# A change to a kernel

A Trainium2 kernel in raw Bass. Each change is traced through the code before it is run; then its result is given, and at the end why.

## The inputs

From the reference program:

~~~python
D_MODEL = 1024
BATCH = 1
SEQ = 512
DEPTH = 2
GRID_W = 64
CTX_LEN = 256
EXPAND = 2
D_INNER = EXPAND * D_MODEL
HG_HEAD_DIM = 128
HG_HEADS = D_INNER // HG_HEAD_DIM
HG_STREAMS = 5
FT_GROUPS = 8
FT_GROUP_DIM = D_INNER // FT_GROUPS
CHUNK = 64
N_MIXERS = 2
N_HGRN = (DEPTH + 1) // 2
N_FOURIER = DEPTH // 2
EPS = 1e-6
DEPTH_2 = 1
N_META = 16
D_RNN = 1024
N_RNN_HEADS = 4
RNN_HEAD_DIM = D_RNN // N_RNN_HEADS
RNN_CONV_WIDTH = 4
RG_LRU_C = 8.0
D_CONV = 1024
CONV_WIDTH = 31
D_FF = 2816
FFN_RESIDUAL_WEIGHT = 0.5
IN_SIZES = (D_RNN, D_RNN, D_CONV, D_CONV, D_MODEL, D_MODEL)
IN_TOTAL = sum(IN_SIZES)
IN_SPLITS = tuple(int(v) for v in np.cumsum(IN_SIZES)[:-1])
_drawn_inputs = setup_inputs
def setup_inputs(seed=0):
    out = dict(first_inputs(seed))
    for name, value in second_inputs(seed + 1).items():
        if name != "x":
            out[name + "_2"] = value
    return out
def setup_inputs(seed=0):
    import zlib
    import numpy as np
    out = dict(_drawn_inputs(seed))
    spreads = {}
    factors = {'ctx': 7.924,
     'c_ctx': 8.0,
     'ada_b': 4.779,
     'norm_g': 3.14,
     'hg_lb_logits': 6.511,
     'hg_norm_g': 4.358,
     'ffn1_norm_2': 6.461,
     'mix_norm_2': 6.388,
     'b_in_2': 9.824,
     'rnn_conv_b_2': 12.127,
     'rg_b_a_2': 61.123,
     'rg_b_x_2': 49.451,
     'conv_dw_b_2': 64.0,
     'conv_ln_g_2': 61.368,
     'conv_ln_b_2': 200.0,
     'conv_b_proj_2': 200.0,
     'ffn2_norm_2': 21.987,
     'final_norm_2': 21.067}
    for name, (base, spread) in spreads.items():
        noise = np.random.default_rng([zlib.crc32(name.encode()), seed]).standard_normal(out[name].shape)
        drawn = base * np.exp(spread * noise) if base else spread * noise
        out[name] = __import__('jax').numpy.asarray(drawn.astype(out[name].dtype))
    for name, factor in factors.items():
        out[name] = (out[name] * factor).astype(out[name].dtype)
    return out
~~~

## The kernel

This version passes the check below. Parts that the changes do not touch are left out, as marked.

~~~python
from contextlib import ExitStack
import numpy as np
import concourse.bass as bass
from concourse import mybir
F32 = mybir.dt.float32
F32R = mybir.dt.float32r
I32 = mybir.dt.int32
ALU = mybir.AluOpType
ACT = mybir.ActivationFunctionType
ds = bass.ds
P = 128
D = 1024
KD = D // P
E = 2048
HEADS = E // P
T = 512
TT = T // P
TC = 256
CT = TC // P
TA = TC + T
AT = TA // P
GROUPS = 8
META = 16
TM = META + T
HALF = TM // 2
DFF = 2816
FT = DFF // P
FF_GROUPS = (8, 8, 6)
DW = 31
RW = 4
EPS = 1e-6
LEVELS = 7
BLK = KD * P
BF = 258
# ... lines 35 to 39 left out
VEC = {}
# ... lines 41 to 44 left out
NVEC = _at
PER = {"head": 25, "mix": 80}
ORDER = ((0, 1, 2, 3, 4), (1, 0, 5, 4, 3))
class Own:
    def __init__(self, eng, sem):
        self.eng, self.sem, self.base, self.i, self.per, self.n = eng, sem, 0, 0, 0, 0
    def mark(self, instruction):
        instruction.then_inc(self.sem, 1)
        self.n += 1
    def wait(self):
        self.eng.wait_ge(self.sem, self.i * self.per + self.base + self.n)
    def link(self, instruction):
        self.mark(instruction)
        self.wait()
    def enter(self, i, per):
        self.base += self.n
        self.n, self.i, self.per = 0, i, per
    def leave(self, trips):
        assert self.n == self.per, f"{self.sem.name}: {self.n} signals an iteration, not {self.per}"
        self.base += trips * self.per
        self.n, self.i, self.per = 0, 0, 0
class Region:
    def __init__(self, nc, start):
        self.nc, self.at, self.start = nc, start, start
    def take(self, name, shape, dt=F32):
        size = int(np.prod(shape[1:])) * 4
        tensor = self.nc.alloc_sbuf_tensor_at(name, shape, dt, offset=self.at)
        self.at += (size + 31) // 32 * 32
        return tensor
    def over(self):
        return Region(self.nc, self.at)
def halves(ap):
    return ap.rearrange("p (a b) -> p a b", a=2)
def program(nc, wts, x_in, ctx_in, meta_in, vec_in, mask_in, ident_in, dft_in, chan_in, out):
    nblocks = wts.shape[0]
    with ExitStack() as top:
        def sem(name):
            return top.enter_context(nc.semaphore(name))
# ... lines 83 to 98 left out
        lbt = g.take("lbt", [P, 6, 2 * HEADS])
# ... lines 100 to 112 left out
        f_st = h.take("f_st", [P, 2, TA])
        v_st = h.take("v_st", [P, TA])
        z_st = h.take("z_st", [P, T])
        z_cur = h.take("z_cur", [P, T])
        Q = h.take("Q", [P, 2, T])
        K = h.take("K", [P, 2, TA])
        ksum = h.take("ksum", [P, T])
        f_tree = h.take("f_tree", [P, 2, TA])
        V = h.take("V", [P, AT, P])
        KT = h.take("KT", [P, 4, P])
        ST = h.take("ST", [P, TT, P])
# ... lines 124 to 166 left out
        ps = top.enter_context(nc.psum_tensor("ps", [P, 8, T], F32))
        w_loaded = [sem(f"w_loaded{s}") for s in range(2)]
        hi_ready = [sem(f"hi_ready{s}") for s in range(2)]
        lo_ready = [sem(f"lo_ready{s}") for s in range(2)]
        w_used = [sem(f"w_used{s}") for s in range(2)]
        phase_over = sem("phase_over")
        vec_in_s, x_in_s, xc_in_s, const_in_s, dft_in_s, chan_in_s, x1_in_s, meta_in_s, out_s = [
            sem(n) for n in ("vec_loaded", "x_loaded", "ctx_loaded", "const_loaded", "dft_loaded",
                             "chan_loaded", "x1_loaded", "meta_loaded", "out_stored")]
        ident_in_s = sem("ident_loaded")
        consts_set = sem("consts_set")
        small = {e: sem(f"small_{e}") for e in ("act", "dve")}
        own_s = {e: sem(f"own_{e}") for e in ("act", "dve")}
        ada_done = sem("ada_done")
        acc_free = sem("acc_free")
        pe_scan, act_scan, dve_scan = sem("pe_scan"), sem("act_scan"), sem("dve_scan")
        PE_SCAN, ACT_SCAN, DVE_SCAN = 18, 8, 14
        def residual_sems(tag):
            return {k: sem(f"{tag}_{k}") for k in ("res", "sq", "add")}
        def norm_sems(tag):
            return {k: sem(f"{tag}_{k}") for k in ("sum", "mean", "root", "tmp", "hi", "lo")}
        N0, N0C, N1, NFIN, NF1, NMIX, NF2, NOUT = [
            norm_sems(t) for t in ("n0", "n0c", "n1", "nfin", "nf1", "nmix", "nf2", "nout")]
        R0, R0C, RC, RF, RA, RD1, RM, RD2 = [
            residual_sems(t) for t in ("r0", "r0c", "rc", "rf", "ra", "rd1", "rm", "rd2")]
        ada_c = sem("ada_c")
        ft_acc, pe_ft, act_ft, dve_ft = sem("ft_acc"), sem("pe_ft"), sem("act_ft"), sem("dve_ft")
        dft_split = {e: sem(f"dft_split_{e}") for e in ("act", "dve")}
        ffn = {t: {k: sem(f"{t}_{k}") for k in ("gate", "up", "hi", "lo")}
               for t in ("f1a", "f1b", "f1c", "f2a", "f2b", "f2c")}
        RP = {t: residual_sems(t) for t in ("f1a", "f1b", "f2a", "f2b")}
        mx_acc, mx_act, mx_dve = sem("mx_acc"), sem("mx_act"), sem("mx_dve")
        ln_pe, ln_act, ln_dve = sem("ln_pe"), sem("ln_act"), sem("ln_dve")
        mg_dve, mg_act = sem("mg_dve"), sem("mg_act")
        def col(name, j, n=1):
            return vec[:, ds(VEC[name] + j, n)]
        def row(t, j):
            return t[:, j] if isinstance(j, int) else t[:, ds(j, 1)].rearrange("p a n -> p (a n)")
        def rate(j):
            return rgc[:, 6:8].rearrange("p a k -> p (a k)")[:, ds(j, 1)]
        class Stream:
            def __init__(self):
                self.base, self.i, self.per = 0, 0, 0
            def enter(self, i, per):
                self.i, self.per = i, per
            def leave(self, trips):
                self.base += trips * self.per
                self.i = self.per = 0
            def slot(self, k):
                return k % 2, self.i * (self.per // 2) + (self.base // 2 + k // 2)
            def wait_done(self, eng, k):
                s, use = self.slot(k)
                eng.wait_ge(w_used[s], use + 2)
        block = top.enter_context(nc.Block())
        @block.sync
        def _(sp):
            with sp.Fori(0, nblocks // 2) as i:
                for s in range(2):
                    sp.wait_ge(lo_ready[s], i + 1)
                    sp.dma_start(w_raw[:, s], wts[ds(i * 2 + s, 1)].rearrange("a p n -> p (a n)")
                                 ).then_inc(w_loaded[s], 16)
        @block.gpsimd
# ... lines 229 to 244 left out
        def _(pe):
            st = Stream()
            over = [0]
            def phase_end():
                over[0] += 1
                pe.drain().then_inc(phase_over, 1)
                pe.wait_ge(phase_over, 3 * over[0])
            def three(outs, whi, wlo, xhi, xlo, start, stop):
                for n, (w, x) in enumerate(((whi, xhi), (whi, xlo), (wlo, xhi))):
                    for o, xp in zip(outs, x):
                        last = nc.tensor.matmul(o, w, xp, start=start and n == 0,
                                                stop=stop and n == 2)
                return last
            def take(k):
                s, use = st.slot(k)
                pe.wait_ge(lo_ready[s], use + 2)
                return s
            def tiles(s, outs, xs, ks, start, stop, first=0):
                for n, k in enumerate(ks):
                    c = slice((first + n) * P, (first + n + 1) * P)
                    last = three(outs, w_hi[:, s, c], w_lo[:, s, c], *xs(k),
                                 start=start and n == 0, stop=stop and n == len(ks) - 1)
                return last
            def whole(hi, lo, a=0, b=T):
                return lambda k: ([hi[:, k, a:b]], [lo[:, k, a:b]])
            def halved(hi, lo):
                return lambda k: ([hi[:, k, 0:HALF], hi[:, k, HALF:TM]],
                                  [lo[:, k, 0:HALF], lo[:, k, HALF:TM]])
            def bank2(b):
                return [ps[:, b, 0:HALF], ps[:, b + 1, 0:HALF]]
            def mean(N, n, src):
                pe.wait_ge(N["sum"], 1)
                if n == TM:
                    for q in range(2):
                        last = nc.tensor.matmul(ps[:, 6 + q, 0:HALF], ones_d[:], src[:, q * HALF:(q + 1) * HALF],
                                                start=True, stop=True)
                else:
                    last = nc.tensor.matmul(ps[:, 6, 0:n], ones_d[:], src[:, 0:n], start=True, stop=True)
                last.then_inc(N["mean"], 1)
            pe.sem_inc(w_used[0], 1)
            pe.sem_inc(w_used[1], 1)
            pe.wait_ge(consts_set, 4)
            with pe.Fori(0, KD) as i:
                st.enter(i, 2)
                for k in range(2):
                    s = take(k)
                    o = ps[:, 7, ds(i * 4 + 2 * k, 2)]
                    tiles(s, [o], whole(c_hi, c_lo, 0, 2), range(KD), True, True).then_inc(w_used[s], 1)
            st.leave(KD)
            mean(N0, T, st_sum[:, 0])
            pe.wait_ge(N0["root"], 1)
            mean(N0C, TC, st_sum[:, 1])
            pe.wait_ge(N0C["lo"], KD)
            pe.wait_ge(ident_in_s, 16)
            phase_end()
            def tile(t):
                return slice(t * P, (t + 1) * P)
            def halves_of(ap, n, half):
                return ap.rearrange("p (m h n) -> p m h n", h=2, n=n)[:, :, half]
            def pe_head(i, j):
                def free(k):
                    pe.wait_ge(acc_free, i * 6 + (k + 1))
                def project(k, part):
                    if i is None:
# ... lines 309 to 318 left out
                    elif part == "c":
                        tiles(k % 2, [ps[:, c, 0:TC]], whole(hc_hi, hc_lo, 0, TC), range(8), True, True
                              ).then_inc(w_used[k % 2], 1)
                    else:
                        s = take(k)
                        free(k)
                        tiles(s, [ps[:, c, 0:2]], whole(c_hi, c_lo, 0, 2), range(8), True, True
                              ).then_inc(w_used[s], 1)
                def dve(n):
                    pe.wait_ge(dve_scan, j * DVE_SCAN + n)
                def act(n):
                    pe.wait_ge(act_scan, j * ACT_SCAN + n)
                def turn_v(ts):
                    if j is None:
                        return
                    if len(ts) == TT:
                        pe.wait_ge(acc_free, j * 6 + 6)
                    else:
                        act(1)
                    for n, t in enumerate(ts):
                        last = nc.tensor.transpose(ps[:, 6, tile(n)], v_st[:, tile(t)], ident[:])
                    last.then_inc(pe_scan, 1)
                def diagonal():
                    if j is None:
                        return
                    dve(1)
                    for t in range(TT):
                        last = nc.tensor.matmul(ps[:, 4, tile(t)], ksum[:, tile(t)], q_st[:, tile(t)],
                                                start=True, stop=True)
                    last.then_inc(pe_scan, 1)
                def level(l):
                    if j is None:
                        return
                    dve(1 + l)
                    for t in range(TT):
                        for d in range(2):
                            last = nc.tensor.matmul(
                                halves_of(ps[:, 5 - l % 2, tile(t)], 2 ** l, 1 - d),
                                K[:, d, tile(CT + t)], halves_of(Q[:, d, tile(t)], 2 ** l, 1 - d),
                                start=True, stop=True)
                    last.then_inc(pe_scan, 1)
                def steps(g_):
                    return [(n, d) for n in range(2 * g_, min(2 * g_ + 2, 5)) for d in range(2)]
                def turn_k(g_):
                    if j is None:
                        return
                    dve(8)
                    act(2 + g_)
                    for x, (n, d) in enumerate(steps(g_)):
                        last = nc.tensor.transpose(ps[:, 6, tile(x)], K[:, d, tile(ORDER[d][n])], ident[:])
                    last.then_inc(pe_scan, 1)
                def outer(g_):
                    if j is None:
                        return
                    act(3 + g_)
                    dve((8, 9, 10)[g_])
                    for x, (n, d) in enumerate(steps(g_)):
                        last = nc.tensor.matmul(ps[:, 4 + g_ % 2, tile(x)], KT[:, x], V[:, ORDER[d][n]],
                                                start=True, stop=True)
                    last.then_inc(pe_scan, 1)
                def output():
                    if j is None:
                        return
                    dve(12)
                    for t in range(TT):
                        o = ps[:, 7, tile(t)]
                        nc.tensor.matmul(o, V[:, CT + t], ST[:, t], start=True, stop=False)
                        nc.tensor.matmul(o, states[:, 1 + t, 0], Q[:, 0, tile(t)], start=False, stop=False)
                        last = nc.tensor.matmul(o, states[:, 4 - t, 1], Q[:, 1, tile(t)], start=False, stop=True)
                    last.then_inc(pe_scan, 1)
                def norm():
                    if j is None:
                        return
                    act(6)
                    nc.tensor.matmul(ps[:, 5], ones_h[:], osq[:], start=True, stop=True).then_inc(pe_scan, 1)
# ... lines 394 to 401 left out
            st.leave(1)
            with pe.Fori(0, HEADS - 1) as j:
                st.enter(j, 6)
                pe_head(j + 1, j)
            st.leave(HEADS - 1)
            pe_head(None, HEADS - 1)
            pe.wait_ge(dve_scan, HEADS * DVE_SCAN)
            phase_end()
            with pe.Fori(0, KD) as i:
# ... lines 411 to 428 left out
                def project(k):
                    if i is None:
                        return
                    s = take(k)
                    pe.wait_ge(ft_acc, i * 4 + (k + 1))
                    tiles(s, [ps[:, k % 2]], whole(g_hi, g_lo), range(8), True, True).then_inc(w_used[s], 1)
                def turn():
                    if j is None:
                        return
                    pe.wait_ge(ft_acc, j * 4 + 4)
                    pe.wait_ge(dve_ft, j * 8 + 1)
                    for a in range(2):
                        for t in range(TT):
                            last = nc.tensor.transpose(ps[:, 4 + a, tile(t)], u_st[:, a, tile(t)], ident[:])
                    last.then_inc(pe_ft, 1)
                def over_tokens(a):
                    if j is None:
                        return
                    pe.wait_ge(dve_ft, j * 8 + (2 + a))
                    for t in range(TT):
                        last = three([ps[:, 6 + a]], u_hi[:, a, tile(t)], u_lo[:, a, tile(t)],
                                     [F_hi[:, t]], [F_lo[:, t]], t == 0, t == TT - 1)
                    last.then_inc(pe_ft, 1)
                def over_channels(m_):
                    if j is None:
                        return
                    pe.wait_ge(dve_ft, j * 8 + 5)
                    for part, c0, n in ((0, 0, BF), (1, 256, 256)):
                        for kk in range(2):
                            last = three([ps[:, 4 + 2 * m_ + part, 0:n]], C_hi[:, part, kk, m_],
                                         C_lo[:, part, kk, m_], [p_hi[:, kk, c0:c0 + n]],
                                         [p_lo[:, kk, c0:c0 + n]], kk == 0, kk == 1)
                    last.then_inc(pe_ft, 1)
# ... lines 462 to 472 left out
            def residual(R, trips, nb, xs, n, nk=KD):
                with pe.Fori(0, trips) as i:
                    st.enter(i, 2 * nb)
                    for a in range(2):
                        o = bank2(2 * a) if n == TM else [ps[:, 2 * a]]
                        for q in range(nb):
                            s = take(a * nb + q)
                            if q == 0:
                                pe.wait_ge(R["res"], i * 2 + (a + 1))
                            tiles(s, o, xs, range(q * KD, q * KD + nk), q == 0, q == nb - 1
                                  ).then_inc(w_used[s], 1)
                st.leave(trips)
# ... lines 485 to 488 left out
            def feed_forward(tags, N, last_tag, n):
# ... lines 490 to 492 left out
                for tag, count in zip(tags, FF_GROUPS):
                    S = ffn[tag]
# ... lines 495 to 503 left out
                    R = RP.get(tag, last_tag)
# ... lines 505 to 553 left out
        def _(act):
# ... lines 555 to 558 left out
            def phase_end():
                over[0] += 1
                act.drain().then_inc(phase_over, 1)
                act.wait_ge(phase_over, 3 * over[0])
            def cut(k):
                s, use = st.slot(k)
                act.wait_ge(w_loaded[s], use * 16 + 16)
                act.wait_ge(w_used[s], use + 1)
                run(w_hi[:, s], w_raw[:, s], ACT.Copy).then_inc(hi_ready[s], 1)
            def after(k):
                st.wait_done(act, k)
                cut(k + 2)
            def root(N, acc, rt_):
                act.wait_ge(N["mean"], 1)
                run(rt_, acc, ACT.Sqrt, bias=eps[:]).then_inc(N["root"], 1)
            def norm_hi(N, hi, tmp, shift):
                for k in range(KD):
                    act.wait_ge(N["tmp"], k + 1)
                    run(hi(k), tmp(k), ACT.Identity, bias=shift(k)).then_inc(N["hi"], 1)
            def squares(R, src, sq):
                for k in range(KD):
                    if k:
                        act.wait_ge(R["add"], k)
                    run(sq, src(k), ACT.Square).then_inc(R["sq"], 1)
            def square_one(R, m_, src, sq, credit):
                act.wait_ge(R["res"], m_ + (1 + credit))
                act.wait_ge(R["add"], m_ + 2)
                run(sq, src, ACT.Square).then_inc(R["sq"], 1)
            for sem_ in (acc_free, ada_c, ft_acc, mx_acc):
                act.sem_inc(sem_, 2)
            for tag in ffn:
                act.sem_inc(ffn[tag]["gate"], 1)
            act.wait_ge(vec_in_s, 16)
            run(csil[:], vec[:, VEC["c"]:VEC["c"] + 2 * KD].rearrange("p (k n) -> p k n", n=2), ACT.Silu
                ).then_inc(small["act"], 1)
            act.wait_ge(small["act"], 1)
            run(c_hi[:], csil[:], ACT.Copy).then_inc(small["act"], 1)
            act.wait_ge(consts_set, 2)
            run(lbt[:, 1:3], lbt[:, 1:3], ACT.Exp).then_inc(small["act"], 1)
            act.wait_ge(consts_set, 3)
            run(rgc[:, 1], rgc[:, 0], ACT.Exp, scale=-1.0).then_inc(small["act"], 1)
# ... lines 600 to 604 left out
            act.wait_ge(R0["add"], KD)
            squares(R0C, lambda k: xc[:, k], st_sq[:, 0:TC])
            with act.Fori(0, KD) as i:
                st.enter(i, 2)
# ... lines 609 to 614 left out
            act.wait_ge(N0["lo"], KD)
            root(N0C, ps[:, 6, 0:TC], st_sq[:, 0:TC])
            norm_hi(N0C, lambda k: hc_hi[:, k], lambda k: st_tmp[:, k % 2, 0:TC], lambda k: ada0[:, k, 1:2])
            phase_end()
            def act_head(i, j):
                def pe(n):
                    act.wait_ge(pe_scan, j * PE_SCAN + n)
                def dve(n):
                    act.wait_ge(dve_scan, j * DVE_SCAN + n)
                def stage(k):
                    if i is None:
                        return
                    after(k)
                    a, c = ps[:, k % 2], ps[:, 2 + k % 2]
                    if k == 0:
                        if j is not None:
                            pe(2)
                        run(q_st[:], a, ACT.Silu).then_inc(acc_free, 1)
                    elif k < 3:
                        if j is not None:
                            dve(2)
                        run(f_st[:, k - 1, TC:TA], a, ACT.Sigmoid)
                        run(f_st[:, k - 1, 0:TC], c[:, 0:TC], ACT.Sigmoid).then_inc(acc_free, 1)
                    elif k == 3:
                        if j is not None:
                            pe(5)
                        run(v_st[:, TC:TA], a, ACT.Copy)
                        run(v_st[:, 0:TC], c[:, 0:TC], ACT.Copy).then_inc(acc_free, 1)
                    elif k == 4:
                        if j is not None:
                            dve(1)
                        run(z_st[:], a, ACT.Silu).then_inc(acc_free, 1)
                    else:
                        run(row(ada1, i), c[:, 0:2], ACT.Identity, bias=col("ada_b1", i)).then_inc(acc_free, 1)
                def copy(n, dst, src):
                    if j is not None:
                        pe(n)
                        run(dst, src, ACT.Copy).then_inc(act_scan, 1)
                def squares_of_output():
                    if j is not None:
                        pe(17)
                        run(osq[:], ps[:, 7], ACT.Square).then_inc(act_scan, 1)
                def finish():
                    if j is not None:
                        pe(18)
                        run(rt[:], ps[:, 5], ACT.Sqrt, bias=eps[:]).then_inc(act_scan, 1)
                        dve(13)
                        run(row(y_hi, j), ytmp[:], ACT.Copy).then_inc(act_scan, 1)
                copy(1, V[:, CT:AT].rearrange("p t v -> p (t v)"), ps[:, 6])
                stage(0)
                copy(5, V[:, 0:CT].rearrange("p t v -> p (t v)"), ps[:, 6, 0:TC])
                stage(1)
                stage(2)
                kt = KT[:].rearrange("p t v -> p (t v)")
                copy(11, kt, ps[:, 6])
                copy(13, kt, ps[:, 6])
# ... lines 671 to 678 left out
            st.leave(1)
            with act.Fori(0, HEADS - 1) as j:
                st.enter(j, 6)
                act_head(j + 1, j)
            st.leave(HEADS - 1)
            act_head(None, HEADS - 1)
            phase_end()
            with act.Fori(0, KD) as i:
# ... lines 687 to 703 left out
            def act_group(i, j):
                def pe(n):
                    act.wait_ge(pe_ft, j * 5 + n)
                def dve(n):
                    act.wait_ge(dve_ft, j * 8 + (n + 1))
                def stage(k):
                    if i is None:
                        return
                    if j is not None:
                        if k < 2:
                            pe(1)
                        else:
                            dve(5 + 2 * (k - 2))
                    if k < 2:
                        run(u_st[:, k], ps[:, k % 2], ACT.Copy).then_inc(ft_acc, 1)
                    else:
                        run(zf_st[:, k - 2], ps[:, k % 2], ACT.Silu).then_inc(ft_acc, 1)
                def hi(n, dst, src):
                    if j is not None:
                        pe(n)
                        run(dst, src, ACT.Copy).then_inc(act_ft, 1)
                def tail(m_):
                    if j is None:
                        return
                    pe(4 + m_)
                    run(o_sb[:], ps[:, 5 + 2 * m_, 0:256], ACT.Copy).then_inc(act_ft, 1)
                    dve(5 + 2 * m_)
                    run(row(y_hi, j * 2 + m_), yg[:], ACT.Copy).then_inc(act_ft, 1)
# ... lines 732 to 758 left out
                def one(i):
                    for a in range(2):
                        for q in range(nb):
                            if ahead or not isinstance(i, int):
                                after(a * nb + q)
                        if sums:
                            square_one(R, i * 2 + a, src(i * 2 + a), sq, 2)
# ... lines 766 to 788 left out
            def block_norm(N, n):
                act.wait_ge(N["sum"], 1)
                if n == TM:
                    root(N, ps[:, 6:8, 0:HALF], halves(n2["sq"][:, 0]))
                    norm_hi(N, lambda k: n_hi[:, k], lambda k: n2["tmp"][:, k % 2], lambda k: zero[:])
                else:
                    root(N, ps[:, 6], n2["sq"][:, 0, 0:T])
                    norm_hi(N, lambda k: n_hi[:, k, META:TM], lambda k: n2["tmp"][:, k % 2, 0:T],
                            lambda k: zero[:])
            def feed_forward(tags, last_R, n, last):
                c0 = TM - n
                for tag, count in zip(tags, FF_GROUPS):
                    S = ffn[tag]
# ... lines 802 to 823 left out
                def out_of(k, dst, func, bias):
                    n = TM if k < 6 else T
                    b0 = 2 * (k % 2)
                    acc = ps[:, b0:b0 + 2, 0:HALF] if n == TM else ps[:, b0]
                    run(halves(dst) if n == TM else dst, acc, func, bias=bias).then_inc(mx_acc, 1)
                def b_in(kind, a):
                    return col("b_in", i * 2 + (kind * KD + a))
                def dve(n):
                    act.wait_ge(mx_dve, i * 12 + n)
# ... lines 833 to 905 left out
        def _(dve):
# ... lines 907 to 911 left out
            def phase_end():
                over[0] += 1
                dve.drain().then_inc(phase_over, 1)
                dve.wait_ge(phase_over, 3 * over[0])
            def cut(k):
                s, use = st.slot(k)
                dve.wait_ge(hi_ready[s], use + 1)
                tt(w_lo[:, s], w_raw[:, s], w_hi[:, s].bitcast(F32), ALU.subtract).then_inc(lo_ready[s], 1)
            def after(k):
                cut(k + 2)
            def sum_squares(R, n, acc, sq):
                for k in range(n):
                    dve.wait_ge(R["sq"], k + 1)
                    if k:
                        dve.wait_ge(R["add"], k)
                        tt(acc, acc, sq, ALU.add).then_inc(R["add"], 1)
                    else:
                        v.tensor_copy(acc, sq).then_inc(R["add"], 1)
            def norm_apply(N, src, gain, shift, tmp, rt_, hi, lo):
                dve.wait_ge(N["root"], 1)
                own.link(v.reciprocal(rt_, rt_))
                for k in range(KD + 1):
                    if k < KD:
                        if k > 1:
                            dve.wait_ge(N["lo"], k - 1)
                        stt(tmp(k), src(k), gain(k), rt_, ALU.mult, ALU.mult).then_inc(N["tmp"], 1)
                    if k:
                        dve.wait_ge(N["hi"], k)
                        stt(lo(k - 1), tmp(k - 1), shift(k - 1), hi(k - 1).bitcast(F32), ALU.add, ALU.subtract
                            ).then_inc(N["lo"], 1)
            def open_sums(R, acc, sq):
                v.memset(acc, 0.0).then_inc(R["add"], 1)
                v.memset(sq, 0.0).then_inc(R["sq"], 1)
            def add_square(R, m_, acc, sq):
                dve.wait_ge(R["sq"], m_ + 1)
                dve.wait_ge(R["add"], m_ + 1)
                tt(acc, acc, sq, ALU.add).then_inc(R["add"], 1)
            def close_sums(R, N, acc, sq):
                dve.wait_ge(R["sq"], KD + 1)
                dve.wait_ge(R["add"], KD + 1)
                tt(acc, acc, sq, ALU.add).then_inc(N["sum"], 1)
# ... lines 953 to 968 left out
            own.link(tt(lbt[:, 0], lb[:, 0], lb[:, 1], ALU.max))
            tt(lbt[:, 1:3], lb, lbt[:, 0:1].broadcast_to([P, 2, 2 * HEADS]), ALU.subtract).then_inc(consts_set, 1)
            lam = vec[:, VEC["lam"]:VEC["lam"] + KD]
            own.link(ts(rgc[:, 0], lam, -1.0, None, ALU.mult))
# ... lines 973 to 977 left out
            dve.wait_ge(small["act"], 3)
            own.link(tt(lbt[:, 3], lbt[:, 1], lbt[:, 2], ALU.add))
            own.link(v.reciprocal(lbt[:, 3], lbt[:, 3]))
            own.link(tt(lbt[:, 4], lbt[:, 1], lbt[:, 3], ALU.mult))
            own.mark(ts(lbt[:, 5], lbt[:, 4], -1.0, 1.0, ALU.mult, ALU.add))
            dve.wait_ge(small["act"], 4)
            z, w, w2, p_ = rgc[:, 1], rgc[:, 2], rgc[:, 3], rgc[:, 4]
            own.link(ts(w, z, 2.0, None, ALU.add))
            own.link(v.reciprocal(w, w))
            own.link(tt(w, w, z, ALU.mult))
            own.link(tt(w2, w, w, ALU.mult))
            own.link(ts(p_, w2, 1.0 / 19, None, ALU.mult))
            for n in range(17, 1, -2):
                own.link(stt(p_, p_, 1.0 / n, w2, ALU.add, ALU.mult))
            own.link(stt(p_, p_, 1.0, w, ALU.add, ALU.mult))
            own.link(ts(rgc[:, 5], lam, -1.0, 0.0, ALU.mult, ALU.max))
            own.link(stt(p_, p_, 2.0, rgc[:, 5], ALU.mult, ALU.add))
            ts(rgc[:, 6], p_, -8.0, None, ALU.mult)
            own.mark(ts(rgc[:, 7], p_, 8.0, None, ALU.mult))
            sum_squares(R0, KD, st_sum[:, 0], st_sq[:])
            dve.wait_ge(R0["add"], KD)
            sum_squares(R0C, KD, st_sum[:, 1, 0:TC], st_sq[:, 0:TC])
            dve.wait_ge(R0C["add"], KD)
            dve.sem_inc(N0["sum"], 1)
            dve.sem_inc(N0C["sum"], 1)
            with dve.Fori(0, KD) as i:
                st.enter(i, 2)
# ... lines 1005 to 1012 left out
            for n in range(2):
                own.mark(stt(scale[:, n], ada0[:, 8:16, n:n + 1].rearrange("p k n -> p (k n)"), 1.0, g0,
                             ALU.add, ALU.mult))
            own.wait()
            norm_apply(N0, lambda k: x0[:, k], lambda k: scale[:, 0, k:k + 1], lambda k: ada0[:, k, 0:1],
                       lambda k: st_tmp[:, k % 2], st_sq[:], lambda k: h_hi[:, k], lambda k: h_lo[:, k])
            norm_apply(N0C, lambda k: xc[:, k], lambda k: scale[:, 1, k:k + 1], lambda k: ada0[:, k, 1:2],
                       lambda k: st_tmp[:, k % 2, 0:TC], st_sq[:, 0:TC], lambda k: hc_hi[:, k], lambda k: hc_lo[:, k])
            dve.wait_ge(const_in_s, 16)
            phase_end()
            def tree(l):
                if l == 0:
                    return f_st[:]
                at = TA - (TA >> (l - 1))
                return f_tree[:, :, at:at + (TA >> l)]
            def dve_head(i, j):
                def pe(n):
                    dve.wait_ge(pe_scan, j * PE_SCAN + n)
                def mine(n):
                    dve.wait_ge(dve_scan, j * DVE_SCAN + n)
                def next_block(k):
                    if i is not None:
                        after(k)
                def prepare():
                    dve.wait_ge(acc_free, j * 6 + 7)
                    for d in range(2):
                        own.mark(ts(f_st[:, d], f_st[:, d], lbt[:, 5, ds(j + d * HEADS, 1)],
                                    lbt[:, 4, ds(j + d * HEADS, 1)], ALU.mult, ALU.add))
                    own.wait()
                    own.mark(ts(K[:], f_st[:], -1.0, 1.0, ALU.mult, ALU.add))
                    tt(Q[:], q_st[:].unsqueeze(1).broadcast_to([P, 2, T]), f_st[:, :, TC:TA], ALU.mult)
                    v.tensor_copy(z_cur[:], z_st[:])
                    own.wait()
                    tt(ksum[:], K[:, 0, TC:TA], K[:, 1, TC:TA], ALU.add).then_inc(dve_scan, 1)
                def place(l, bank, signal=False):
                    last = v.copy_predicated(ST[:], masks[:, l].unsqueeze(1).broadcast_to([P, TT, P]),
                                             ps[:, bank].rearrange("p (t s) -> p t s", t=TT))
                    if signal:
                        last.then_inc(dve_scan, 1)
                    else:
                        own.mark(last)
                def merge(l):
                    n = 2 ** l
                    prev = tree(l).rearrange("p d (m h) -> p d m h", h=2)
                    if l == 0:
                        pe(2)
                    own.mark(tt(tree(l + 1), prev[:, :, :, 0], prev[:, :, :, 1], ALU.mult))
                    if l == 0:
                        place(LEVELS, 4)
                    own.wait()
                    pe((3, 4, 6, 7, 8, 9, 10)[l])
                    mine(1 + l)
                    for t, t0, size in ((Q, TC, T), (K, 0, TA)):
                        for d in range(2):
                            half = 1 - d if t is Q else d
                            part = t[:, d].rearrange("p (m h n) -> p m h n", h=2, n=n)[:, :, half]
                            by = prev[:, d, t0 // (2 * n):, 1 - half].unsqueeze(2).broadcast_to(
                                [P, size // (2 * n), n])
                            last = tt(part, part, by, ALU.mult)
                    last.then_inc(dve_scan, 1)
                    place(l, 5 - l % 2, l == LEVELS - 1)
                def passed(g_):
                    pe((12, 14, 16)[g_])
                    whole_tile = tree(LEVELS)
                    acc = ps[:, 4 + g_ % 2].rearrange("p (x c) -> p x c", c=P)
                    for x, n in enumerate(range(2 * g_, min(2 * g_ + 2, 5))):
                        if n == 0:
                            own.mark(v.tensor_copy(states[:, 0], acc[:, 0:2]))
                        else:
                            if x or g_ == 0:
                                own.wait()
                            for d in range(2):
                                tile_ = ORDER[d][n]
                                last = stt(states[:, n, d], states[:, n - 1, d], whole_tile[:, d, tile_:tile_ + 1],
                                           acc[:, 2 * x + d], ALU.mult, ALU.add)
                                if d == 1 and x == min(2, 5 - 2 * g_) - 1:
                                    last.then_inc(dve_scan, 1)
                                else:
                                    own.mark(last)
                def finish():
                    dve.wait_ge(act_scan, j * ACT_SCAN + 7)
                    own.link(v.reciprocal(rt[:], rt[:]))
                    own.link(stt(ytmp[:], ps[:, 7], col("hg_g", 0), rt[:], ALU.mult, ALU.mult))
                    tt(ytmp[:], ytmp[:], z_cur[:], ALU.mult).then_inc(dve_scan, 1)
                    dve.wait_ge(act_scan, j * ACT_SCAN + 8)
                    tt(row(y_lo, j), ytmp[:], row(y_hi, j).bitcast(F32), ALU.subtract).then_inc(dve_scan, 1)
                if j is None:
                    for k in range(6):
                        after(k)
                    return
                prepare()
                next_block(0)
                merge(0)
                merge(1)
                merge(2)
                next_block(1)
                merge(3)
                merge(4)
                merge(5)
                next_block(2)
                merge(6)
                passed(0)
                next_block(3)
                mine(10)
                passed(1)
                mine(11)
                passed(2)
                next_block(4)
                next_block(5)
                finish()
            st.enter(0, 6)
            dve_head(0, None)
            st.leave(1)
            with dve.Fori(0, HEADS - 1) as j:
                st.enter(j, 6)
                own.enter(j, PER["head"])
                dve_head(j + 1, j)
            st.leave(HEADS - 1)
            own.leave(HEADS - 1)
            dve_head(None, HEADS - 1)
            phase_end()
            dve.wait_ge(x1_in_s, 16)
# ... lines 1135 to 1160 left out
            def dve_group(i, j):
                def lo(n, dst, src, hi):
                    if j is not None:
                        dve.wait_ge(act_ft, j * 8 + n)
                        tt(dst, src, hi.bitcast(F32), ALU.subtract).then_inc(dve_ft, 1)
                def next_block(k):
                    if i is not None:
                        after(k)
                def mirror(m_):
# ... lines 1170 to 1205 left out
                def one(i, cuts):
                    for a in range(2):
                        for q in range(nb):
                            if cuts:
                                after(a * nb + q)
                        st.wait_done(dve, a * nb + nb - 1)
                        r_ = out_row(i * 2 + a)
                        acc = ps[:, 2 * a:2 * a + 2, 0:HALF] if n == TM else ps[:, 2 * a]
                        r_ = halves(r_) if n == TM else r_
                        stt(r_, acc, factor(i * 2 + a), r_, ALU.mult, ALU.add).then_inc(R["res"], 1)
                        if sums:
                            add_square(R, i * 2 + a, *sums)
# ... lines 1218 to 1240 left out
            def block_norm(N, name, n):
                c0 = TM - n
                norm_apply(N, lambda k: hb[:, k, c0:TM], lambda k: col(name, k), lambda k: zero[:],
                           lambda k: n2["tmp"][:, k % 2, 0:n], n2["sq"][:, 0, 0:n],
                           lambda k: n_hi[:, k, c0:TM], lambda k: n_lo[:, k, c0:TM])
            def feed_forward(tags, last_R, N, n, last):
                c0 = TM - n
                for tag, count in zip(tags, FF_GROUPS):
                    S = ffn[tag]
# ... lines 1250 to 1273 left out
            with dve.Fori(0, KD // 2) as i:
                st.enter(i, 14)
                own.enter(i, PER["mix"])
                def staged(k):
                    dve.wait_ge(mx_acc, i * 14 + (k + 3))
                def mine(n):
                    dve.wait_ge(mx_dve, i * 12 + n)
                def actv(n):
                    dve.wait_ge(mx_act, i * 8 + n)
                def tap(a, t):
                    dst = row(cv, i * 2 + a)
                    src = vpad[:, META + t:META + t + T]
                    w_ = col("dw", i * 2 + (t * KD + a))
                    if t == 0:
                        own.link(ts(dst, src, w_, col("dwb", i * 2 + a), ALU.mult, ALU.add))
                    else:
                        own.link(stt(dst, src, w_, dst, ALU.mult, ALU.add))
                def product(a):
                    staged(3 + 2 * a)
                    tt(vpad[:, DW - 1:DW - 1 + TM], gvs[:], ggs[:], ALU.mult).then_inc(mx_dve, 1)
                    mine(5 + a)
# ... lines 1295 to 1327 left out
                for a in range(2):
# ... lines 1329 to 1332 left out
                    own.link(stt(pp[:, a], pp[:, a], 2.0, dd[:], ALU.mult, ALU.mult))
                    ts(pp[:, a], pp[:, a], 2.0 ** -100, None, ALU.max).then_inc(mx_dve, 1)
                for a in range(2):
                    actv(5 + a)
# ... lines 1337 to 1397 left out
def _cols(a):
    return np.asarray(a).reshape(-1, P).T
def _blocks(w, ks=None):
    w = np.asarray(w)
    k, m = w.shape[0] // P, w.shape[1] // P
    tiles = w.reshape(k, P, m, P).transpose(2, 1, 0, 3)
    groups, at = [], 0
    for n in ks or (KD,) * (k // KD):
        part = tiles[:, :, at:at + n]
        if n < KD:
            part = np.concatenate([part, np.zeros((m, P, KD - n, P), w.dtype)], axis=2)
        groups.append(part.reshape(m, P, BLK))
        at += n
    return groups
# ... lines 1412 to 1427 left out
    def feed_forward(name):
        gu, down = _blocks(i[name + "_w_gu_2"][0])[0], _blocks(i[name + "_w_down_2"][0], FF_GROUPS)
        blocks, at = [], 0
        for n, d in zip(FF_GROUPS, down):
            for j in range(at, at + n):
                blocks += [gu[j], gu[FT + j]]
            blocks += list(d)
            at += n
        return blocks
# ... lines 1437 to 1452 left out
def _vectors(i):
    c = np.stack([_cols(i["c"][0]), _cols(i["c_ctx"])], axis=2).reshape(P, 2 * KD)
    lb = np.asarray(i["hg_lb_logits"]).reshape(2, 2, HEADS, P).transpose(3, 0, 1, 2).reshape(P, -1)
    parts = [c, _cols(i["ada_b"][0]), _cols(i["ada_b"][1]), _cols(i["norm_g"][0]), _cols(i["norm_g"][1]), lb,
             _cols(i["hg_norm_g"][0]), _cols(i["final_g"]), _cols(i["ffn1_norm_2"][0]), _cols(i["mix_norm_2"][0]),
             _cols(i["b_in_2"][0]), _cols(i["rnn_conv_w_2"][0]), _cols(i["rnn_conv_b_2"][0]),
             _cols(i["rg_b_a_2"][0]), _cols(i["rg_b_x_2"][0]), _cols(i["rg_lambda_2"][0]),
             _cols(i["conv_dw_w_2"][0]), _cols(i["conv_dw_b_2"][0]), _cols(i["conv_ln_g_2"][0]),
             _cols(i["conv_ln_b_2"][0]), _cols(i["conv_b_proj_2"][0]), _cols(i["ffn2_norm_2"][0]),
             _cols(i["final_norm_2"])]
    return np.ascontiguousarray(np.concatenate(parts, axis=1))
def _turned(a):
    a = np.asarray(a)
    return np.ascontiguousarray(a.reshape(a.shape[0], KD, P).transpose(2, 1, 0))
# ... lines 1467 to 1479 left out
def kernel(**inputs):
# ... lines 1481 to 1489 left out
    for name, a in given.items():
        arrays[f"in_{name}_dram"] = a
        args.append(nc.dram_tensor(f"in_{name}_dram", a.shape, mybir.dt.from_np(a.dtype), kind="ExternalInput").ap())
    args.append(nc.dram_tensor("out_0_dram", (P, KD, T), F32, kind="ExternalOutput").ap())
# ... lines 1494 to 1497 left out
~~~

## The check

Each version is built for the chip and then run in the instruction-level simulator with its race detector on. The run must end, and the outputs must be finite and agree with the reference within bounds. A version can fail by a data race, a semaphore race, a deadlock, NaN or inf, wrong values, a read of memory that it has not written, or a refusal by the build. The simulator fills memory that was never written with NaN and refuses most reads of bytes that still belong to an earlier tile.

## Change 1, to the kernel above

~~~diff
--- before.py
+++ after.py
@@ -180,7 +180,9 @@
         ada_done = sem("ada_done")
         acc_free = sem("acc_free")
         pe_scan, act_scan, dve_scan = sem("pe_scan"), sem("act_scan"), sem("dve_scan")
-        PE_SCAN, ACT_SCAN, DVE_SCAN = 18, 8, 14
+        PE_SCAN, ACT_SCAN, DVE_SCAN = 18, 8, 13
+        gates_ready = sem("gates_ready")
+        z_taken = sem("z_taken")
         def residual_sems(tag):
             return {k: sem(f"{tag}_{k}") for k in ("res", "sq", "add")}
         def norm_sems(tag):
@@ -327,7 +329,7 @@
                 def dve(n):
                     pe.wait_ge(dve_scan, j * DVE_SCAN + n)
                 def act(n):
-                    pe.wait_ge(act_scan, j * ACT_SCAN + n)
+                    pe.wait_ge(act_scan, (j + 1) * ACT_SCAN + n)
                 def turn_v(ts):
                     if j is None:
                         return
@@ -341,7 +343,7 @@
                 def diagonal():
                     if j is None:
                         return
-                    dve(1)
+                    pe.wait_ge(gates_ready, j + 1)
                     for t in range(TT):
                         last = nc.tensor.matmul(ps[:, 4, tile(t)], ksum[:, tile(t)], q_st[:, tile(t)],
                                                 start=True, stop=True)
@@ -349,7 +351,10 @@
                 def level(l):
                     if j is None:
                         return
-                    dve(1 + l)
+                    if l == 0:
+                        pe.wait_ge(act_scan, j * ACT_SCAN + 7)
+                    else:
+                        dve(l)
                     for t in range(TT):
                         for d in range(2):
                             last = nc.tensor.matmul(
@@ -362,7 +367,7 @@
                 def turn_k(g_):
                     if j is None:
                         return
-                    dve(8)
+                    dve(7)
                     act(2 + g_)
                     for x, (n, d) in enumerate(steps(g_)):
                         last = nc.tensor.transpose(ps[:, 6, tile(x)], K[:, d, tile(ORDER[d][n])], ident[:])
@@ -371,7 +376,7 @@
                     if j is None:
                         return
                     act(3 + g_)
-                    dve((8, 9, 10)[g_])
+                    dve((7, 8, 9)[g_])
                     for x, (n, d) in enumerate(steps(g_)):
                         last = nc.tensor.matmul(ps[:, 4 + g_ % 2, tile(x)], KT[:, x], V[:, ORDER[d][n]],
                                                 start=True, stop=True)
@@ -379,7 +384,7 @@
                 def output():
                     if j is None:
                         return
-                    dve(12)
+                    dve(11)
                     for t in range(TT):
                         o = ps[:, 7, tile(t)]
                         nc.tensor.matmul(o, V[:, CT + t], ST[:, t], start=True, stop=False)
@@ -586,6 +591,7 @@
                 run(sq, src, ACT.Square).then_inc(R["sq"], 1)
             for sem_ in (acc_free, ada_c, ft_acc, mx_acc):
                 act.sem_inc(sem_, 2)
+            act.sem_inc(act_scan, ACT_SCAN)
             for tag in ffn:
                 act.sem_inc(ffn[tag]["gate"], 1)
             act.wait_ge(vec_in_s, 16)
@@ -632,7 +638,7 @@
                         run(q_st[:], a, ACT.Silu).then_inc(acc_free, 1)
                     elif k < 3:
                         if j is not None:
-                            dve(2)
+                            dve(1)
                         run(f_st[:, k - 1, TC:TA], a, ACT.Sigmoid)
                         run(f_st[:, k - 1, 0:TC], c[:, 0:TC], ACT.Sigmoid).then_inc(acc_free, 1)
                     elif k == 3:
@@ -642,7 +648,7 @@
                         run(v_st[:, 0:TC], c[:, 0:TC], ACT.Copy).then_inc(acc_free, 1)
                     elif k == 4:
                         if j is not None:
-                            dve(1)
+                            act.wait_ge(z_taken, j + 1)
                         run(z_st[:], a, ACT.Silu).then_inc(acc_free, 1)
                     else:
                         run(row(ada1, i), c[:, 0:2], ACT.Identity, bias=col("ada_b1", i)).then_inc(acc_free, 1)
@@ -658,7 +664,7 @@
                     if j is not None:
                         pe(18)
                         run(rt[:], ps[:, 5], ACT.Sqrt, bias=eps[:]).then_inc(act_scan, 1)
-                        dve(13)
+                        dve(12)
                         run(row(y_hi, j), ytmp[:], ACT.Copy).then_inc(act_scan, 1)
                 copy(1, V[:, CT:AT].rearrange("p t v -> p (t v)"), ps[:, 6])
                 stage(0)
@@ -1034,16 +1040,20 @@
                     if i is not None:
                         after(k)
                 def prepare():
-                    dve.wait_ge(acc_free, j * 6 + 7)
+                    if i is None:
+                        return
+                    dve.wait_ge(acc_free, i * 6 + 7)
+                    if j is not None:
+                        mine(11)
+                        pe(17)
                     for d in range(2):
-                        own.mark(ts(f_st[:, d], f_st[:, d], lbt[:, 5, ds(j + d * HEADS, 1)],
-                                    lbt[:, 4, ds(j + d * HEADS, 1)], ALU.mult, ALU.add))
+                        own.mark(ts(f_st[:, d], f_st[:, d], lbt[:, 5, ds(i + d * HEADS, 1)],
+                                    lbt[:, 4, ds(i + d * HEADS, 1)], ALU.mult, ALU.add))
                     own.wait()
                     own.mark(ts(K[:], f_st[:], -1.0, 1.0, ALU.mult, ALU.add))
                     tt(Q[:], q_st[:].unsqueeze(1).broadcast_to([P, 2, T]), f_st[:, :, TC:TA], ALU.mult)
-                    v.tensor_copy(z_cur[:], z_st[:])
                     own.wait()
-                    tt(ksum[:], K[:, 0, TC:TA], K[:, 1, TC:TA], ALU.add).then_inc(dve_scan, 1)
+                    tt(ksum[:], K[:, 0, TC:TA], K[:, 1, TC:TA], ALU.add).then_inc(gates_ready, 1)
                 def place(l, bank, signal=False):
                     last = v.copy_predicated(ST[:], masks[:, l].unsqueeze(1).broadcast_to([P, TT, P]),
                                              ps[:, bank].rearrange("p (t s) -> p t s", t=TT))
@@ -1055,13 +1065,15 @@
                     n = 2 ** l
                     prev = tree(l).rearrange("p d (m h) -> p d m h", h=2)
                     if l == 0:
+                        dve.wait_ge(gates_ready, j + 1)
                         pe(2)
                     own.mark(tt(tree(l + 1), prev[:, :, :, 0], prev[:, :, :, 1], ALU.mult))
                     if l == 0:
                         place(LEVELS, 4)
                     own.wait()
                     pe((3, 4, 6, 7, 8, 9, 10)[l])
-                    mine(1 + l)
+                    if l:
+                        mine(l)
                     for t, t0, size in ((Q, TC, T), (K, 0, TA)):
                         for d in range(2):
                             half = 1 - d if t is Q else d
@@ -1090,17 +1102,21 @@
                                 else:
                                     own.mark(last)
                 def finish():
-                    dve.wait_ge(act_scan, j * ACT_SCAN + 7)
+                    dve.wait_ge(act_scan, (j + 1) * ACT_SCAN + 7)
                     own.link(v.reciprocal(rt[:], rt[:]))
                     own.link(stt(ytmp[:], ps[:, 7], col("hg_g", 0), rt[:], ALU.mult, ALU.mult))
                     tt(ytmp[:], ytmp[:], z_cur[:], ALU.mult).then_inc(dve_scan, 1)
-                    dve.wait_ge(act_scan, j * ACT_SCAN + 8)
+                    dve.wait_ge(act_scan, (j + 1) * ACT_SCAN + 8)
                     tt(row(y_lo, j), ytmp[:], row(y_hi, j).bitcast(F32), ALU.subtract).then_inc(dve_scan, 1)
+                def take_z():
+                    if i is not None:
+                        v.tensor_copy(z_cur[:], z_st[:]).then_inc(z_taken, 1)
                 if j is None:
                     for k in range(6):
                         after(k)
+                    prepare()
+                    take_z()
                     return
-                prepare()
                 next_block(0)
                 merge(0)
                 merge(1)
@@ -1113,13 +1129,15 @@
                 merge(6)
                 passed(0)
                 next_block(3)
+                mine(9)
+                passed(1)
                 mine(10)
-                passed(1)
-                mine(11)
                 passed(2)
                 next_block(4)
+                prepare()
                 next_block(5)
                 finish()
+                take_z()
             st.enter(0, 6)
             dve_head(0, None)
             st.leave(1)
~~~

### Trace

1. Hunks in order.
   - Constants: `DVE_SCAN` goes 14 to 13; semaphores `gates_ready` and `z_taken` are new.
   - PE `act(n)`: base becomes `(j + 1) * ACT_SCAN`.
   - PE `diagonal`: waits `gates_ready` at j+1 (bank 4, `ksum`, `q_st`).
   - PE `level`: l=0 waits `act_scan` at j*8+7 (bank 5); otherwise `dve(l)`.
   - `turn_k`, `outer`, `output`: DVE numbers drop by one.
   - ACT: `act.sem_inc(act_scan, ACT_SCAN)` at the start; `dve(1)` for `f_st`; `z_taken` for `z_st`; `dve(12)` for `ytmp`.
   - DVE `prepare`: works on head i, waits `acc_free` i*6+7, `mine(11)` and `pe(17)`, and signals `gates_ready`; the `z_cur` copy leaves it.
   - DVE `merge`: waits `gates_ready`, then `mine(l)` for l>0.
   - DVE `finish`: shifted `act_scan` waits; new `take_z`.
   - DVE sequence: prologue calls `prepare` and `take_z`; the body calls `prepare` between `next_block(4)` and `next_block(5)`, and `take_z` last.

2. `dve_scan` per head. Increments now: seven merge multiplies 1..7, `place` of level 6 is 8, `passed` gives 9, 10, 11, `finish` 12, 13. That is 13, matching `DVE_SCAN`. `turn_k` `dve(7)` is the last K multiply; `outer` `(7, 8, 9)` are that multiply, level 6's placement (read of bank 5) and `passed(0)`; `output` `dve(11)` is `passed(2)`. ACT's `dve(12)` is the `ytmp` multiply. `mine(9)` and `mine(10)` follow `passed(0)` and `passed(1)`. PE's closing wait is 16*13=208, the total of 15 loop heads plus the last.

3. `act_scan`. It starts at 8, and each head adds 8: copies 1..5, squares 6, root 7, `y_hi` 8. Head 0's first copy makes 9 = (0+1)*8+1. Head 15's last makes 136 = 16*8+8. Level 0 at j=0 waits 7, met by the initial 8, with no earlier reader of bank 5. At j=7 it waits 63 = 8+6*8+7, head 6's `run(rt[:], ps[:, 5], ACT.Sqrt...)`. At j=15 it waits 127, head 14's root. Can two sources meet a wait ambiguously? The bulk increment and all later ones come from ACT, and the bulk one precedes the phase barrier; the values rise in one order.

4. `gates_ready`. The prologue makes 1 for head 0; iteration j makes j+2 for head j+1; iteration 14 makes 16. `diagonal` and `merge(0)` of head 15 wait 16. In `dve_head(None, 15)` `prepare` returns at once.

5. The `own` count. Loop body: `prepare` 3, trees 7, unsignalled placements 7 (levels 0..5 and the diagonal), `passed` 2+3+1=6, `finish` 2. That is 25, equal to `PER["head"]`, so the assertion holds. The prologue's three marks raise `n`, and `enter` folds them into `base`. The final head has 22 marks outside any loop, again carried by `n`.

6. Does the early `prepare` overwrite operands of head j? It rewrites K, Q and `ksum` for head j+1. Readers of head j on PE are `diagonal`, levels, `turn_k` (last signal 15) and `output` (signal 17, reading Q). PE signals run turn_v 1, diagonal 2, levels 0 and 1 3 and 4, context turn 5, levels 2..6 6..10, turn_k/outer 11..16, output 17, norm 18, agreeing with `pe((3, 4, 6, 7, 8, 9, 10)[l])` and `(12, 14, 16)`. So `pe(17)` frees all three; the Trainium skill's tensor engine page says matmuls complete in program order.

7. The inputs of `prepare`. `acc_free` starts at 2; stages 0..4 of head i bring it to 2+6i+5 = i*6+7. Thus `q_st`, both `f_st` halves and `z_st` are written. The next overwrite of `f_st` waits `dve(1)` of head i, after `merge(0)`'s reads of `tree(0)`, its only late reader. The next `q_st` write waits `pe(2)`, i.e. `diagonal`, itself after `gates_ready`. The Q multiply carries no signal, but it precedes `ksum` on DVE, a strict FIFO queue per the skill's PSUM page, and `ksum`'s issue waits on K's mark. PE's level 0 reads Q after `diagonal` has waited on that signal.

8. PSUM banks, since `diagonal` of head j+1 may now run before `finish` of head j. Bank 4 was last read by `passed(2)`; `mine(11)` in `prepare` comes before the signal, so it is free. Bank 5 is held by norm and the root: closed by step 3's wait. Bank 6 in `turn_v` keeps its old `acc_free` wait; `outer(2)` also waited on the third KT copy. Bank 7 is still read by `finish` of head j; `output` of head j+1 waits its `dve(11)`, which DVE issues after that `finish`. Level 1 reuses bank 4 behind `dve(1)`, which follows `place(LEVELS, 4)`.

9. `z_cur` and `z_st`. `take_z` for head j+1 comes after `finish` of head j, whose wait for ACT's eighth signal depends on completion of the `z_cur` multiply. So the old z is no longer needed. `z_taken` reaches 1 in the prologue and j+2 at the end of trip j. ACT's stage 4 in trip j replaces head j's `z_st` after j+1: trip 0 needs 1, trip 14 needs 15. The final head's `z_cur` is copied at the end of trip 14. That copy reads `z_st` behind `prepare`'s `acc_free` wait, and `finish` reads `z_cur` after many completed later DVE operations.

10. Could the added waits form a cycle? `prepare` in trip j needs PE `output` of head j, which needs `passed(2)`, already issued, and ACT's stage 4 for head j+1. Stage 4 needs block 4, whose low part comes from `next_block(2)`, and `z_taken` from the previous trip. ACT's later stage order and PE's call order are left out. In the old sequence DVE's `next_block(4)` and `next_block(5)`, fed by ACT's stages 4 and 5, already preceded `finish`, so those stages must precede ACT's wait for `ytmp`. `next_block(4)` already requires stage 4's `after(4)`; its activation has only the `z_taken` wait left. PE's `project(5)` uses block 5 from `next_block(3)`, and PE's norm needs only squares. Block 7, delayed by `prepare`, serves head j+2. In the prologue `after(5)` precedes `prepare`, and ACT runs with no scan waits there. No wait leads back.

11. Merge 0 and constants. Its new `gates_ready` wait covers Q, K and `ksum` before in-place scaling; `f_st` was waited by `own.wait()`. `lbt` columns are read at i + d*16, from 0 to 31, within 2*HEADS. Operand shapes and dtypes are unchanged, no storage is added, and two more semaphores leave the roughly 150 printed names below the 256 on the core, of which some are reserved.

12. No fault was found. The riskiest new access is the early rewrite of Q and K beside head j's `output`; `pe(17)` closes it, with level 0's `act_scan` wait next for bank 5. The residual doubt lies in the omitted call order of PE and ACT. The forecast is a pass.

Verdict before the run: it passes the check (chance of passing: 90 in 100).

### Result

The version passed the check.

## Why change 1 passed

A near version failed with a data race:

~~~text
PsumBankConflict: PSUM bank conflict (core 0): PE WRITE(ps) and the earlier Activation READ(ps) both use PSUM bank 5, partitions 0-31, and nothing orders them: the earlier instruction is Activation instruction #93 and engine PE is only synchronized with Activation instructions through #90.
Prior Instruction I-3707 : ACT Activation wait:S[pe_scan]>=R[Activation_tmp_3704] out=[dt.float32@rt_91_set:[[512, 128], [1, 512]]] in=[dt.float32@ps_set+2560:[[4096, 128], [1, 512]], dt.float32@eps_56_set:[[1, 128], [1, 1]], 1, 0] func=ActivationFunctionType.Sqrt  update:S[act_scan]++1
[cut]
~~~

From that version to this one:

~~~diff
--- before.py
+++ after.py
@@ -330,5 +330,5 @@
                     pe.wait_ge(dve_scan, j * DVE_SCAN + n)
                 def act(n):
-                    pe.wait_ge(act_scan, j * ACT_SCAN + n)
+                    pe.wait_ge(act_scan, (j + 1) * ACT_SCAN + n)
                 def turn_v(ts):
                     if j is None:
@@ -352,5 +352,7 @@
                     if j is None:
                         return
-                    if l:
+                    if l == 0:
+                        pe.wait_ge(act_scan, j * ACT_SCAN + 7)
+                    else:
                         dve(l)
                     for t in range(TT):
@@ -590,4 +592,5 @@
             for sem_ in (acc_free, ada_c, ft_acc, mx_acc):
                 act.sem_inc(sem_, 2)
+            act.sem_inc(act_scan, ACT_SCAN)
             for tag in ffn:
                 act.sem_inc(ffn[tag]["gate"], 1)
@@ -1100,9 +1103,9 @@
                                     own.mark(last)
                 def finish():
-                    dve.wait_ge(act_scan, j * ACT_SCAN + 7)
+                    dve.wait_ge(act_scan, (j + 1) * ACT_SCAN + 7)
                     own.link(v.reciprocal(rt[:], rt[:]))
                     own.link(stt(ytmp[:], ps[:, 7], col("hg_g", 0), rt[:], ALU.mult, ALU.mult))
                     tt(ytmp[:], ytmp[:], z_cur[:], ALU.mult).then_inc(dve_scan, 1)
-                    dve.wait_ge(act_scan, j * ACT_SCAN + 8)
+                    dve.wait_ge(act_scan, (j + 1) * ACT_SCAN + 8)
                     tt(row(y_lo, j), ytmp[:], row(y_hi, j).bitcast(F32), ALU.subtract).then_inc(dve_scan, 1)
                 def take_z():
~~~

The easiest break was PSUM bank 5. `prepare` for head j+1 now precedes `finish` of head j, so `gates_ready` lets PE start head j+1 while ACT may still owe head j's `run(rt[:], ps[:, 5], ACT.Sqrt, bias=eps[:])`. `level(0)` then writes bank 5.

In the original kernel `dve(1 + l)` protected it. For level 0 that wait meant `ksum`, issued after the previous head's `finish`, which had waited for the root.

The near version kept only `if l:` before `dve(l)`, so level 0 had no wait of its own. Its message names this pair: a PE write against a Sqrt read at `ps_set+2560`, which is 5*512, with ACT instruction #93 unsynchronized because PE was ordered only through #90.

Now `pe.wait_ge(act_scan, j * ACT_SCAN + 7)` closes it. `act.sem_inc(act_scan, ACT_SCAN)` makes head j-1's root bring the count to 8+8(j-1)+7 = 8j+7, and head 0 passes on the initial 8. The `(j + 1) * ACT_SCAN` waits follow that shift.

The rule comes from the message, and the Trainium skill's PSUM page agrees: two engines on one bank and quadrant must be ordered. The near version on a chip: not run.

The trace in hindsight. The forecast was right. Steps 3 and 8 decided it: they name the earlier head's Sqrt read of bank 5 and close it with the level 0 wait. The recount agrees: 63 = 8+6*8+7 at j=7, 127 = 8+14*8+7 at j=15, 13 `dve_scan` signals, and 25 `own` marks (3+7+7+6+2).



Step 6's PE signal order and step 3's five copies rest partly on left-out lines. Step 10 infers where ACT's later stages stand from the old sequence. The pass settles, for the simulator, the doubt about that order and about a waiting cycle.

To carry over. When a software-pipelined head's preparation moves ahead of the previous head's finish, list every PSUM bank the next head writes first, and find the wait that orders each write after the previous head's last read by another engine.
